# One transformer layer: modulation, several token mixers and a gated feed-forward

A Trainium2 kernel in raw Bass, and a series of changes to it. Each change is traced through the code, then its result is given.

The weights arrive as unit pairs that the sync engine loads into four `raw` slots; for each unit the scalar engine writes the high part `whi`, gpsimd writes the low part `wlo`, and the tensor engine multiplies. In the eight-block projection loop, tensor step n uses unit 20 + n and then runs the side work `beside(n)`, while the scalar engine at step n makes unit 24 + n before its own `beside(n)`. `unit_hi`, `unit_ready` and `unit_used` tie these engines together, and `used(u)` shows that the last one stands `SPLIT` = 4 ahead of the units consumed. The same sync queue carries modulation tiles, eight to a quarter, through four `modw` slots: from quarter 8 on, the vector engine accumulates a quarter with `mod_step`, as in `add_mod`, the tensor engine sums it in `sum_columns`, and `finish_mod` adds the bias into `modc`. `mod_landed`, `mod_used`, `mod_summed` and `mod_read` order that path, and from quarter 9 on each quarter's sum follows the preceding quarter's `finish_mod`.

## The inputs

The reference program's inputs, by name, type and shape:

~~~text
x: float32 [1, 512, 2048]
c: float32 [1, 2048]
norm_mix_gain: float32 [1, 2048]
norm_ffn_gain: float32 [1, 2048]
w_mod: float32 [1, 2048, 12288]
b_mod: float32 [1, 12288]
w_in: float32 [1, 2048, 4672]
w_out: float32 [1, 2048, 2048]
pool_w: float32 [1, 4, 128, 128]
pool_scale: float32 [1, 512]
gla_w_gk_up: float32 [1, 16, 256]
gla_b_gk: float32 [1, 256]
gla_norm_gain: float32 [1, 128]
nsa_q_gain: float32 [1, 64]
nsa_k_gain: float32 [1, 3, 64]
nsa_cmp_pos: float32 [1, 2, 32, 64]
nsa_cmp_w1: float32 [1, 2, 2048, 256]
nsa_cmp_w2: float32 [1, 2, 256, 64]
w_ffn_in: float32 [1, 2048, 11264]
w_ffn_out: float32 [1, 5632, 2048]
~~~

## The kernel

This version passes the check below. Parts that the changes do not touch are left out, as marked.

~~~python
from contextlib import ExitStack
import numpy as np
import concourse.bass as bass
from concourse import mybir
P = 128
D = 2048
S = 512
T = S // P
KD = D // P
U = 512
FFN = -(-8 * D // (3 * 256)) * 256
FG = FFN // (4 * P)
H, G, DH = 16, 4, 64
R = H // G
NCMP = 32
CST = 16
LH = 4
LEVELS = (64, 32, 16, 8, 4, 2, 1)
POOL_WINDOWS = (2, 4, 8, 16)
EPS = 1e-6
FAR = 1e30
UNITS_IN = 16 + 4 + 8 * KD
UNITS_OUT = 4 * KD
UNITS_FFN = 2 * KD + 16
UNITS = UNITS_IN + UNITS_OUT + FG * UNITS_FFN
RAW = 8
SPLIT = 4
V_C, V_GMIX, V_GFFN, V_B, V_GKB, V_PSC, V_SLOPE, V_POS, V_END = 0, 16, 32, 48, 144, 146, 150, 166, 198
M_SHA, M_SCA, M_GA, M_SCF, M_SHF, M_GF = 0, 16, 32, 48, 64, 80
R_QG, R_KG, R_GLA, R_END = 0, 64, 256, 384
F32, F32R, U32 = mybir.dt.float32, mybir.dt.float32r, mybir.dt.uint32
ALU = mybir.AluOpType
ACT = mybir.ActivationFunctionType
AX = mybir.AxisListType
class Chain:
    def __init__(self, eng, sem):
        self.eng, self.sem, self.n, self.off = eng, sem, 0, 0
    def __call__(self, ins):
        self.n += 1
        ins.then_inc(self.sem, 1)
        self.eng.wait_ge(self.sem, self.off + self.n)
    def enter(self, i, per):
        self.start, self.per, self.off = self.n, per, i * per
    def leave(self, count):
        assert self.n - self.start == self.per, (self.n - self.start, self.per)
        self.n, self.off = self.start + count * self.per, 0
def layer_kernel(nc, xt, wstream, mstream, vecs, rows, tabs, cmp_tab, up, pool_w, w1, w2, out):
    with ExitStack() as ctx:
        def sem(name):
            return ctx.enter_context(nc.semaphore(name))
# ... lines 51 to 70 left out
        KB = 1024
# ... lines 72 to 158 left out
        ps = ctx.enter_context(nc.psum_tensor("ps", [P, 8, U], F32))
        raw_landed = [sem(f"raw_landed{i}") for i in range(4)]
        mod_landed = [sem(f"mod_landed{i}") for i in range(4)]
        unit_hi, unit_ready, unit_used = sem("unit_hi"), sem("unit_ready"), sem("unit_used")
        dve_steps = sem("dve_steps")
        tile_done, proj_saved = sem("tile_done"), sem("proj_saved")
        x_landed, small_landed = [sem(f"x_landed{i}") for i in range(4)], sem("small_landed")
        act_own, dve_own = sem("act_own"), sem("dve_own")
        sq_ready, sq_summed, var_ready, std_ready = sem("sq_ready"), sem("sq_summed"), sem("var_ready"), sem("std_ready")
        xn_ready = sem("xn_ready")
        cact_ready = sem("cact_ready")
        mod_used, mod_summed, hm_ready = sem("mod_used"), sem("mod_summed"), sem("hm_ready")
        mod_pe, mod_read, hm_full, hm_hi = (sem(n) for n in ("mod_pe", "mod_read", "hm_full", "hm_hi"))
        gla_const, nsa_const, dist_landed = sem("gla_const"), sem("nsa_const"), sem("dist_landed")
        w1_landed, w2_landed = sem("w1_landed"), sem("w2_landed")
        pe_gla, dve_gla, act_gla = sem("pe_gla"), sem("dve_gla"), sem("act_gla")
        lev_e, lev_exp, lev_qk, lev_att, lev_cp = sem("lev_e"), sem("lev_exp"), sem("lev_qk"), sem("lev_att"), sem("lev_cp")
        st_psum, st_ready, kd_psum, kd_saved, o_psum = (sem("st_psum"), sem("st_ready"), sem("kd_psum"),
                                                       sem("kd_saved"), sem("o_psum"))
        o_squared, o_copied, g_silu = sem("o_squared"), sem("o_copied"), sem("g_silu")
        pool_pe, pool_act = sem("pool_pe"), sem("pool_act")
        xs_shift, bd_zeroed, c_saved, c_gt, c_hid, c_hsaved, c_out, c_dve, c_act = (
            sem(n) for n in ("xs_shift", "bd_zeroed", "c_saved", "c_gt", "c_hid", "c_hsaved", "c_out", "c_dve", "c_act"))
        qk_var, qk_std, qk_norm = (sem(n) for n in ("qk_var", "qk_std", "qk_norm"))
        n_qk, n_tr, n_trs = sem("n_qk"), sem("n_tr"), sem("n_trs")
        s_psum, s_saved, p_ready, pt_psum, pt_saved, pv_done = (sem(n) for n in (
            "s_psum", "s_saved", "p_ready", "pt_psum", "pt_saved", "pv_done"))
        cs_psum, cs_ready, cp_ready, cpt_psum, cpt_saved, cpv_done, o_saved = (sem(n) for n in (
            "cs_psum", "cs_ready", "cp_ready", "cpt_psum", "cpt_saved", "cpv_done", "o_saved"))
        m_psum, m_hi, m_lo, mixed = sem("m_psum"), sem("m_hi"), sem("m_lo"), sem("mixed")
        x1_landed, x1_ready, x1_sq, x1_summed, u_ready, f_var, f_std, f_v, f_hi, f_ready = (sem(n) for n in (
            "x1_landed", "x1_ready", "x1_sq", "x1_summed", "u_ready", "f_var", "f_std", "f_v", "f_hi", "f_ready"))
        gate_done, gate_saved, up_saved, h_hi, h_lo, y_done, y_added = (sem(n) for n in (
            "gate_done", "gate_saved", "up_saved", "h_hi", "h_lo", "y_done", "y_added"))
        stored, kz_zeroed = sem("stored"), sem("kz_zeroed")
        block = ctx.enter_context(nc.Block())
        U_LG, U_N, U_OUT, U_FFN = 16, 20, UNITS_IN, UNITS_IN + UNITS_OUT
        @block.sync
        def _(sp):
            def load_units(j, slot, wait=True):
                if wait:
                    sp.wait_ge(unit_ready, 2 * j - 6)
                sp.dma_start(raw[:, 2 * slot:2 * slot + 2, :].rearrange("p a b -> p (a b)"),
                             wstream[bass.ds(j * P, P), :]).then_inc(raw_landed[slot], 16)
            def load_mod(m, slot, wait=True, shared=False):
                if wait:
                    sp.wait_ge(mod_used, m - 3)
                    if shared:
                        sp.wait_ge(mod_pe, m - 3)
                sp.dma_start(modw[:, slot, :], mstream[bass.ds(m * P, P), :]).then_inc(mod_landed[slot], 16)
            sp.dma_start(vec[:, :], vecs).then_inc(small_landed, 16)
            sp.dma_start(ident[:, :], tabs[:, 0:P]).then_inc(small_landed, 16)
            sp.dma_start(ones[:, :], tabs[:, P:2 * P]).then_inc(small_landed, 16)
            for n in range(4):
                sp.dma_start(xT[:, 4 * n:4 * n + 4, :].rearrange("p a b -> p (a b)"),
                             xt[:, 4 * n * S:(4 * n + 4) * S]).then_inc(x_landed[n], 16)
            for m in range(4):
                load_mod(m, m, wait=False)
            for j in range(4):
                load_units(j, j, wait=False)
            with sp.Fori(1, 16) as i:
                for s in range(4):
                    load_mod(4 * i + s, s, shared=True)
            with sp.Fori(0, 13) as i:
                for s in range(4):
                    load_units(4 * i + 4 + s, s)
            load_units(56, 0)
            load_units(57, 1)
            sp.wait_ge(c_hid, 2)
            with sp.Fori(0, 4) as i:
                for s in range(4):
                    load_units(4 * i + 58 + s, (s + 2) % 4)
                    load_mod(8 * i + 64 + 2 * s, 2 * s % 4)
                    load_mod(8 * i + 65 + 2 * s, (2 * s + 1) % 4)
            for j in range(74, 78):
                load_units(j, j % 4)
            with sp.Fori(0, 8) as i:
                for s in range(4):
                    load_mod(4 * i + 96 + s, s)
            with sp.Fori(0, 4) as i:
                for s in range(4):
                    load_units(8 * i + 78 + 2 * s, (2 * s + 2) % 4)
                    load_units(8 * i + 79 + 2 * s, (2 * s + 3) % 4)
                    for e in range(3):
                        load_mod(12 * i + 128 + 3 * s + e, (3 * s + e) % 4)
            for j in range(110, 124):
                load_units(j, j % 4)
                if 112 <= j < 120:
                    load_mod(2 * j - 48, (2 * j - 48) % 4)
                    load_mod(2 * j - 47, (2 * j - 47) % 4)
            with sp.Fori(0, (UNITS // 2 - 124) // 4) as i:
                for s in range(4):
                    load_units(4 * i + 124 + s, s)
            for j in range(124 + (UNITS // 2 - 124) // 4 * 4, UNITS // 2):
                load_units(j, j % 4)
            for d in range(KD):
                sp.wait_ge(y_added, 16 * (FG - 1) + d + 5)
                sp.dma_start(out[d * P:(d + 1) * P, :], x1T[:, d, :]).then_inc(stored, 16)
            sp.wait_ge(stored, 16 * KD)
        @block.gpsimd
        def _(pool):
            def low_parts(first, stop):
                with pool.Fori(first, stop) as i:
                    for r in range(8):
                        s = r % SPLIT
                        pool.wait_ge(unit_hi, 8 * i + r + 1)
                        nc.gpsimd.tensor_tensor(wlo[:, s, :], raw[:, r, :], whi[:, s, :].bitcast(F32),
                                                ALU.subtract).then_inc(unit_ready, 1)
            TT = nc.gpsimd.tensor_tensor
            def low_part(u):
                pool.wait_ge(unit_hi, u + 1)
                TT(wlo[:, u % SPLIT, :], raw[:, u % 8, :], whi[:, u % SPLIT, :].bitcast(F32),
                   ALU.subtract).then_inc(unit_ready, 1)
            low_parts(0, U_OUT // 8)
            for u in range(U_OUT // 8 * 8, U_OUT):
                low_part(u)
            def gains(g):
                q_gain = row[:, R_QG:R_QG + DH].unsqueeze(1).to_broadcast([P, T * R, DH])
                TT(qn[:, :, :].rearrange("p t (r d) -> p (t r) d", d=DH),
                   q_tok[:, bass.ds(g, 1), :, :].rearrange("p g t (r d) -> p (g t r) d", d=DH), q_gain, ALU.mult)
                for b in range(2):
                    k_gain = row[:, R_KG + (1 + b) * DH:R_KG + (2 + b) * DH].unsqueeze(1).to_broadcast([P, T, DH])
                    for a in range(2):
                        ins = TT(kn[:, :, (2 * b + a) * DH:(2 * b + a + 1) * DH], kv_tok[b][:, :, bass.ds(g * DH, DH)],
                                 k_gain, ALU.mult)
                ins.then_inc(n_qk, 1)
            pool.wait_ge(qk_norm, 2)
            pool.wait_ge(c_gt, 32)
            gains(0)
            for u in range(U_OUT, U_OUT + 4):
                low_part(u)
            with pool.Fori(1, G) as g:
                pool.wait_ge(n_tr, 4 * g)
                pool.wait_ge(qk_norm, 3)
                gains(g)
            low_parts((U_OUT + 4) // 8, UNITS // 8)
            for u in range(UNITS // 8 * 8, UNITS):
                low_part(u)
        def used(u):
            return u + SPLIT
        @block.tensor
        def _(pe):
            def passes(acc, xa, xb, wa, wb, x_stationary, first, last):
                for n, (xo, wo) in enumerate(((xa, wa), (xb, wa), (xa, wb))):
                    lhs, rhs = (xo, wo) if x_stationary else (wo, xo)
                    ins = nc.tensor.matmul(acc, lhs, rhs, start=first and n == 0, stop=last and n == 2)
                return ins
            def token_block(u0, xH, xL, nk, bank, free, after, shifted):
                for k in range(nk):
                    s = k % SPLIT
                    pe.wait_ge(unit_ready, u0 + (k + 1))
                    for t in range(T):
# ... lines 311 to 317 left out
                        if t == T - 1:
                            ins.then_inc(unit_used, 1)
                        elif k == nk - 1:
                            ins.then_inc(tile_done, 1)
                    after(k)
            def column_block(u0, xH, xL, free, x_ready, bank, after=None):
                for k in range(KD):
# ... lines 325 to 327 left out
                    for c in range(4):
# ... lines 329 to 333 left out
                        if c == 3:
                            ins.then_inc(unit_used, 1)
                        elif k == KD - 1:
                            ins.then_inc(tile_done, 1)
                    if after is not None:
# ... lines 339 to 354 left out
            def sum_squares(k):
                pe.wait_ge(sq_ready, k + 1)
                nc.tensor.matmul(ps[:, 0, :], ones[:, :], xsq[:, k % 2, :], start=k == 0,
                                 stop=k == KD - 1).then_inc(sq_summed, 1)
            def square_pair(d):
                sum_squares(2 * d)
                sum_squares(2 * d + 1)
            pe.wait_ge(small_landed, 48)
            pe.wait_ge(cact_ready, 1)
            modulate(0, square_pair)
            with pe.Fori(1, 8) as i:
                modulate(i)
            def sum_columns(q, bank):
                pe.wait_ge(mod_used, 8 * q + 8)
                pe.wait_ge(mod_read, q + 1)
                for j in range(4):
                    ins = nc.tensor.matmul(ps[:, bank, j:j + 1], macc[:, j * P:(j + 1) * P], ones[:, 0:1],
                                           start=True, stop=True)
                ins.then_inc(mod_summed, 1)
# ... lines 374 to 457 left out
            def pool_mix(g):
                pe.wait_ge(pool_act, g + 1)
                nc.tensor.matmul(ps[:, 4 + g, :], poolw[:, g * P:(g + 1) * P], poolD[:, g, :],
                                 start=True, stop=True).then_inc(pool_pe, 1)
# ... lines 462 to 475 left out
            def beside(n):
                if n == 0:
                    gate_inputs()
                elif n < 5:
                    level_part(0, n - 1)
                elif 10 <= n < 38:
                    level_part(1 + (n - 10) // 4, (n - 10) % 4)
                elif n == 39:
                    decayed_keys()
                elif 40 <= n < 44:
                    linear_attention(n - 40)
                elif 48 <= n < 52:
                    pool_windows(n - 48)
                elif 52 <= n < 56:
                    pool_mix(n - 52)
                elif 66 <= n < 74:
                    compress(0, 2 * (n - 66))
                elif n == 75:
                    pe.wait_ge(c_hsaved, 1)
                    pe.wait_ge(w2_landed, 16)
                    for m in range(2):
                        ins = nc.tensor.matmul(ps[:, 6, 0:DH], hid[:, m, :], w2s[:, 0, m, :], start=m == 0, stop=m == 1)
                    ins.then_inc(c_out, 1)
                elif n == 78:
                    pe.wait_ge(c_dve, 1)
                    nc.tensor.transpose(ps[:, 7, 0:P], kcn[:, :, :].rearrange("p a b -> p (a b)"),
                                        ident[:, :]).then_inc(c_out, 1)
                elif 79 <= n < 87:
                    compress(1, 2 * (n - 79))
                elif 88 <= n < 92:
                    g = n - 88
                    pe.wait_ge(c_act, g + 1)
                    pe.wait_ge(c_dve, 2)
                    for m in range(2):
                        ins = nc.tensor.matmul(ps[:, 6 + g % 2, 0:DH], hrep[:, m, :], w2s[:, 1, m, :],
                                               start=m == 0, stop=m == 1)
                    ins.then_inc(c_out, 1)
                elif n in (100, 106, 112, 118):
                    if n == 100:
                        pe.wait_ge(c_saved, 1)
                    sum_columns(8 + (n - 100) // 6, 7)
            for i in range(8):
                u0 = U_N + KD * i
                if i == 3:
                    column_block(u0, hmH, hmL, lambda c: (proj_saved, 4 * i + c + 1), lambda k: (hm_ready, KD), 0,
                                 after=lambda k: beside(KD * i + k))
                else:
                    token_block(u0, hmH, hmL, KD, 0, lambda t: (proj_saved, 4 * i + t + 1),
                                after=lambda k: beside(KD * i + k), shifted=i == 4)
            pe.wait_ge(c_saved, 1)
            units = [(t, r, b) for t in range(T) for r in range(R) for b in range(2)]
            NU = len(units)
            with pe.Fori(0, G) as g:
                pe.wait_ge(n_qk, g + 1)
                pe.wait_ge(o_saved, 4 * g + 4)
                for a in range(2):
                    for t in range(T):
                        ins = nc.tensor.transpose(ps[:, a, t * P:(t + 1) * P], qn[:, t, a * P:(a + 1) * P], ident[:, :])
                    ins.then_inc(n_tr, 1)
                for b in range(2):
                    for t in range(T):
                        ins = nc.tensor.transpose(ps[:, 3 + b, t * P:(t + 1) * P], kn[:, t, b * P:(b + 1) * P], ident[:, :])
                    ins.then_inc(n_tr, 1)
                pe.wait_ge(n_trs, 4 * g + 4)
                def scores(n):
                    t, r, b = units[n]
                    if n >= 3:
                        pe.wait_ge(s_saved, 32 * g + (n - 2))
                    if n == 2:
                        pe.wait_ge(mod_read, g + 13)
                    w = (t + 1) * P
                    nc.tensor.matmul(ps[:, n % 3, 0:w], qT[:, r // 2, t * P:(t + 1) * P],
                                     kz[:, 2 * b + r % 2, 0:w], start=True, stop=True).then_inc(s_psum, 1)
                def cmp_scores(t):
                    if t:
                        pe.wait_ge(o_saved, 4 * g + t + 4)
                    for r in range(R):
# ... lines 553 to 575 left out
                def cmp_values(t):
                    pe.wait_ge(cpt_saved, 4 * g + (t + 1))
                    nc.tensor.matmul(ps[:, 7, 256:512], pcT[:, :], bd[:, bass.ds(g, 1), :].rearrange("p a b -> p (a b)"),
                                     start=True, stop=True).then_inc(cpv_done, 1)
# ... lines 580 to 597 left out
                pe.wait_ge(s_saved, 32 * g + 30)
                sum_columns(g + 12, 2)
            pe.wait_ge(o_saved, 20)
            for k in range(4, KD):
# ... lines 602 to 620 left out
            def norm_sum(c):
                pe.wait_ge(x1_sq, c + 1)
                nc.tensor.matmul(ps[:, 7, :], ones[:, :], x1sq[:, c % 2, :], start=c == 0,
                                 stop=c == KD - 1).then_inc(x1_summed, 1)
            for c in range(KD):
# ... lines 626 to 634 left out
                if c in (3, 6, 8, 11, 14):
                    sum_columns({3: 16, 6: 17, 8: 18, 11: 19, 14: 20}[c], 6)
            norm_sum(KD - 1)
            def hf_ready(k):
                return f_ready, k + 1
            for kq in range(4):
                for p in range(3):
                    for b in range(2):
                        n = 6 * kq + 2 * p + b
                        weight_unit(U_FFN + n, n % 4, 2 * p + b, kq, hfH, hfL, KD, hf_ready)
                        if n in (4, 16, 23):
                            sum_columns({4: 21, 16: 22, 23: 23}[n], 6)
            pe.wait_ge(mod_read, 25)
            for b in range(2):
                for kq in range(4):
                    weight_unit(U_FFN + 24 + 4 * b + kq, kq, 6 + b, kq, hfH, hfL, KD)
            def gate_tile(u, n, p):
                pe.wait_ge(gate_saved, n - 1)
                for kq in range(4):
                    weight_unit(u + kq, kq, 2 * (p % 2), kq, hfH, hfL, KD)
            def up_tile(u, n, p):
                pe.wait_ge(up_saved, n - 1)
                for kq in range(4):
                    weight_unit(u + kq, kq, 2 * (p % 2) + 1, kq, hfH, hfL, KD)
            def down_tiles(u, g):
                for d in range(KD):
                    pe.wait_ge(y_added, 16 * g + d + 1)
                    weight_unit(u + d, d % 4, 4 + d % 4, 0, huH, huL, 4,
                                (lambda k: (h_lo, 4 * g + (k + 1))) if d == 0 else None)
            with pe.Fori(0, FG - 1) as j:
                base = U_FFN + 32 + UNITS_FFN * j
                gate_tile(base, 4 * j + 4, 0)
# ... lines 667 to 673 left out
        def _(act):
            A = nc.scalar.activation
            def split(rounds, first, stop):
                for k in range(first, stop):
                    if k % 2 == 0:
                        act.wait_ge(raw_landed[k % 8 // 2], 16 * rounds + 16 * (k // 8 + 1))
                    act.wait_ge(unit_used, 8 * rounds + (k + 1))
                    A(whi[:, k % SPLIT, :], raw[:, k % 8, :], ACT.Copy).then_inc(unit_hi, 1)
# ... lines 682 to 715 left out
            def high(u):
                if u % 2 == 0:
                    act.wait_ge(raw_landed[u % 8 // 2], 16 * (u // 8 + 1))
                act.wait_ge(unit_used, u + 1)
                A(whi[:, u % SPLIT, :], raw[:, u % 8, :], ACT.Copy).then_inc(unit_hi, 1)
            def save_tile(i, t):
# ... lines 722 to 725 left out
                if i == 3:
                    for a in range(2):
                        g = 2 * (t % 2) + a
                        ins = A(xs[0:64, t // 2, g, 0:S], ps[a * 64:(a + 1) * 64, t, :], ACT.Copy)
                elif i < 6:
                    dst = (u_tok, v_tok, g_tok, None, kv_tok[0], kv_tok[1])[i]
                    ins = A(dst[:, t, :], ps[:, t, :], ACT.Copy)
# ... lines 733 to 736 left out
            def compress_hidden(v):
                act.wait_ge(c_hid, v + 1)
                for m in range(2):
                    ins = A(hid[:, m, :], ps[:, 4 + m, 0:P], ACT.Silu)
                ins.then_inc(c_hsaved, 1)
            def repeat_hidden(g):
                for r in range(R):
                    ins = A(hrep[:, :, r * 32:(r + 1) * 32], hid[:, :, g * 32:(g + 1) * 32], ACT.Copy)
                ins.then_inc(c_act, 1)
            def beside(n):
                if n == 0:
                    act.wait_ge(pe_gla, 2)
                    A(gN[:, :, :].rearrange("p a b -> p (a b)"), ps[:, 6, 0:256], ACT.Sigmoid).then_inc(act_gla, 1)
                elif n == 1:
                    act.wait_ge(dve_gla, 2)
                    A(ee[1][:, :, :], ee[0][:, :, :], ACT.Exp).then_inc(act_gla, 1)
                    act.wait_ge(act_gla, 3)
                    A(ee[1][:, :, :], ee[1][:, :, :], ACT.Ln, bias=1.0).then_inc(act_gla, 1)
                elif n in (7, 8, 11, 15, 19, 23, 27):
                    l = {7: 1, 8: 2, 11: 3, 15: 4, 19: 5, 23: 6, 27: 7}[n]
                    act.wait_ge(lev_e, l)
                    A(ee[l % 2][:, :, :], ee[l % 2][:, :, :], ACT.Exp).then_inc(lev_exp, 1)
                elif n == 31:
                    act.wait_ge(lev_e, 8)
                    A(ee[0][:, :, :], ee[0][:, :, :], ACT.Exp)
                    A(elast[:, :, :], elast[:, :, :], ACT.Exp)
                    A(ee[1][:, :, :], bb[1][:, :, :], ACT.Exp).then_inc(lev_exp, 1)
                elif n == 39:
                    act.wait_ge(kd_psum, 1)
                    for m in range(2):
                        A(kdN[:, 2 * m:2 * m + 2, :].rearrange("p a b -> p (a b)"), ps[:, 4 + m, :],
                          ACT.Copy).then_inc(kd_saved, 1)
                elif 40 <= n < 44:
                    t = n - 40
                    act.wait_ge(o_copied, t + 1)
                    A(gsq[:, t, :], v_tok[:, t, :], ACT.Square).then_inc(o_squared, 1)
                    if t == 3:
                        act.wait_ge(o_psum, 4)
                        act.wait_ge(lev_qk, 8)
                        act.dma_start(w1s[:, :, :].rearrange("p a b -> p (a b)"), w1[0]).then_inc(w1_landed, 16)
                elif n == 46:
                    act.wait_ge(var_ready, 2)
                    A(rstd[:, :], ss[:, :], ACT.Sqrt).then_inc(std_ready, 1)
                elif 48 <= n < 52:
                    g = n - 48
                    act.wait_ge(pool_pe, g + 1)
                    A(poolD[:, g, :], ps[:, 4 + g, :], ACT.Copy).then_inc(pool_act, 1)
                    A(g_tok[:, g, :], g_tok[:, g, :], ACT.Silu).then_inc(g_silu, 1)
                elif 52 <= n < 56:
                    g = n - 52
                    act.wait_ge(pool_pe, 5 + g)
                    A(poolT[:, g, :], ps[:, 4 + g, :], ACT.Copy,
                      scale=vec[:, V_PSC + g:V_PSC + g + 1]).then_inc(pool_act, 1)
                    if g == 3:
                        act.dma_start(w2s[:, :, :, :].rearrange("p a b c -> p (a b c)"), w2).then_inc(w2_landed, 16)
                elif n == 74:
                    compress_hidden(0)
                    act.dma_start(w1s[:, :, :].rearrange("p a b -> p (a b)"), w1[1]).then_inc(w1_landed, 16)
                elif n == 76:
                    act.wait_ge(var_ready, 3)
                    A(rstd[:, 0:1], ss[:, 0:1], ACT.Sqrt).then_inc(std_ready, 1)
                elif n == 79:
                    act.wait_ge(c_out, 2)
                    A(kcT[:, :], ps[:, 7, 0:P], ACT.Copy).then_inc(c_dve, 1)
                elif n == 87:
                    compress_hidden(1)
                    act.wait_ge(c_hsaved, 2)
                    repeat_hidden(0)
                elif 88 <= n < 92:
                    g = n - 88
                    act.wait_ge(c_out, 3 + g)
                    act.wait_ge(bd_zeroed, 1)
                    for r in range(R):
                        ins = A(bd[r * 32:(r + 1) * 32, g, r * DH:(r + 1) * DH],
                                ps[r * 32:(r + 1) * 32, 6 + g % 2, 0:DH], ACT.Copy)
                    if g < 3:
                        repeat_hidden(g + 1)
                    else:
                        ins.then_inc(c_saved, 1)
                elif n == 102:
                    act.wait_ge(qk_var, 1)
                    A(rk[:, :, :], rk[:, :, :], ACT.Sqrt).then_inc(qk_std, 1)
                elif n == 120:
                    act.wait_ge(qk_var, 2)
                    A(rq[:, 0, :], rq[:, 0, :], ACT.Sqrt).then_inc(qk_std, 1)
            for i in range(8):
                for k in range(KD):
                    u = U_N + KD * i + k
                    if k == KD - 1:
                        for t in range(3):
                            save_tile(i, t)
                    high(u + 4)
                    if k == KD - 1:
                        save_tile(i, 3)
                    beside(KD * i + k)
            o = 2 * P
            act.dma_start(dist[:, :], tabs[:, o + 20 * P:o + 24 * P]).then_inc(dist_landed, 16)
            act.dma_start(cmpb[:, :, :].rearrange("p a b -> p (a b)"), cmp_tab).then_inc(nsa_const, 16)
            act.wait_ge(qk_var, 3)
            A(rq[:, 1, :], rq[:, 1, :], ACT.Sqrt).then_inc(qk_std, 1)
            units = [(t, r, b) for t in range(T) for r in range(R) for b in range(2)]
            with act.Fori(0, G) as g:
                act.wait_ge(kz_zeroed, 1)
                for a in range(2):
                    half = slice(a * 64, (a + 1) * 64)
                    A(kcg[half, a, :], kcT[half, bass.ds(g * NCMP, NCMP)], ACT.Copy)
                for n in range(2):
                    act.wait_ge(n_tr, 4 * g + n + 1)
                    A(qT[:, n, :], ps[:, n, :], ACT.Copy).then_inc(n_trs, 1)
                for b in range(2):
                    act.wait_ge(n_tr, 4 * g + b + 3)
                    for a in range(2):
                        half = slice(a * 64, (a + 1) * 64)
                        ins = A(kz[half, 2 * b + a, :], ps[half, 3 + b, :], ACT.Copy)
                    ins.then_inc(n_trs, 1)
                def exps(n):
                    t, r, b = units[n]
                    w = (t + 1) * P
                    act.wait_ge(s_saved, 32 * g + (n + 1))
# ... lines 856 to 890 left out
            def square(c):
                act.wait_ge(x1_ready, c + 1)
                if c >= 2:
                    act.wait_ge(x1_summed, c - 1)
                A(x1sq[:, c % 2, :], x1T[:, c, :], ACT.Square).then_inc(x1_sq, 1)
# ... lines 896 to 903 left out
            def hf_high(k):
                act.wait_ge(f_v, k + 1)
                A(hfH[:, k, :], uT[:, k, :], ACT.Identity,
                  bias=modc[:, M_SHF + k:M_SHF + k + 1]).then_inc(f_hi, 1)
            FIRST = (U_FFN + 4) // 8
            def gate_act(n, b):
                act.wait_ge(gate_saved, n)
                act.wait_ge(up_saved, n - 1)
                A(gsil[:, b % 2, :], ps[:, 2 * (b % 2), :], ACT.Silu).then_inc(gate_saved, 1)
            def h_high(n, b):
                act.wait_ge(up_saved, n + 1)
                A(huH[:, b, :], hfull[:, b % 2, :], ACT.Copy).then_inc(h_hi, 1)
# ... lines 916 to 936 left out
            h_high(3, 3)
            with act.Fori(0, FG - 1) as j:
                rounds = 6 * j + (U_FFN + 36) // 8
                split(rounds, 0, 4)
# ... lines 941 to 950 left out
        def _(dve):
            own = Chain(dve, dve_own)
            V = nc.vector
# ... lines 954 to 956 left out
            def mod_step(q, d, e):
# ... lines 958 to 967 left out
                else:
                    ins.then_inc(mod_used, 1)
                    dve.wait_ge(mod_used, 8 * q + (d + 1))
            def add_mod(q):
                for d in range(8):
                    mod_step(q, d, 0)
                    mod_step(q, d, 1)
# ... lines 975 to 990 left out
            dve.wait_ge(cact_ready, 1)
            with dve.Fori(0, 2) as i:
                own.enter(i, 8)
                half_mod(i)
# ... lines 995 to 997 left out
            V.reciprocal(xvar[:, :], xvar[:, :]).then_inc(var_ready, 1)
            with dve.Fori(0, 4) as i:
                own.enter(i, 8)
                half_mod(i + 2)
# ... lines 1002 to 1005 left out
            own.leave(4)
            with dve.Fori(0, 2) as i:
                own.enter(i, 8)
                half_mod(i + 6)
# ... lines 1010 to 1014 left out
            for k in range(KD + 1):
# ... lines 1016 to 1018 left out
                if k:
                    dve.wait_ge(hm_hi, k)
                    V.tensor_tensor(hmL[:, k - 1, :], xT[:, k - 1, :], hmH[:, k - 1, :].bitcast(F32),
                                    ALU.subtract).then_inc(hm_ready, 1)
            def finish_mod(q, bank):
                dve.wait_ge(mod_summed, q + 1)
                V.tensor_tensor(modc[:, bass.ds(32 + 4 * (q - 8), 4)], ps[:, bank, 0:4],
                                vec[:, bass.ds(V_B + 32 + 4 * (q - 8), 4)], ALU.add).then_inc(mod_read, 1)
                dve.wait_ge(mod_read, q + 2)
# ... lines 1028 to 1055 left out
            def halves(a, hs):
                return a.rearrange("p f s -> p (f s)").rearrange("p (n a s) -> p n a s", a=2, s=hs)
# ... lines 1058 to 1127 left out
            own(V.reciprocal(rstd[:, :], rstd[:, :]))
            dve.wait_ge(o_copied, T)
            for t in range(T):
                o = v_tok[:, t, :].rearrange("p (h d) -> p h d", h=LH)
                own(V.tensor_tensor(o, o, rstd[:, 4 * t:4 * t + 4].unsqueeze(2).to_broadcast([P, LH, P]), ALU.mult))
                own(V.tensor_tensor(o, o, row[:, R_GLA:R_GLA + P].unsqueeze(1).to_broadcast([P, LH, P]), ALU.mult))
                dve.wait_ge(g_silu, t + 1)
                V.tensor_tensor(v_tok[:, t, :], v_tok[:, t, :], g_tok[:, t, :], ALU.mult).then_inc(dve_gla, 1)
            dve.wait_ge(pool_act, 8)
            V.memset(bd[:, :, :], 0.0).then_inc(bd_zeroed, 1)
            for c in range(4):
                dve.wait_ge(proj_saved, 17 + c)
                for a in range(2):
                    ins = V.tensor_copy(xs[64:128, c // 2, 2 * (c % 2) + a, 0:S - 1], ps[a * 64:(a + 1) * 64, c, 1:S])
                ins.then_inc(xs_shift, 1)
            dve.wait_ge(xs_shift, 4)
            dve.wait_ge(proj_saved, 20)
            dve.wait_ge(dve_gla, 6)
            for v in range(2):
                if v:
                    dve.wait_ge(c_hid, 1)
                for i in range(16):
                    src = xs[:, v, :, 2 * i:2 * i + 512].rearrange("p g (n s) -> p g n s", s=CST)[:, :, :, 0]
                    V.tensor_scalar(gt[:, i, :].rearrange("p (g n) -> p g n", g=G), src,
                                    vec[:, V_POS + 16 * v + i:V_POS + 16 * v + i + 1], None, ALU.add).then_inc(c_gt, 1)
                if v == 0:
                    dve.wait_ge(c_out, 1)
                    own(V.tensor_copy(kcn[:, 0, :], ps[:, 6, 0:DH]))
                    own(V.tensor_tensor(kcn[:, 1, :], kcn[:, 0, :], kcn[:, 0, :], ALU.mult))
                    own(V.tensor_reduce(ss[:, 0:1], kcn[:, 1, :], AX.X, ALU.add))
                    V.tensor_scalar(ss[:, 0:1], ss[:, 0:1], 1.0 / DH, EPS, ALU.mult, ALU.add).then_inc(var_ready, 1)
                    dve.wait_ge(std_ready, 3)
                    own(V.reciprocal(rstd[:, 0:1], rstd[:, 0:1]))
                    own(V.tensor_scalar(kcn[:, 0, :], kcn[:, 0, :], rstd[:, 0:1], None, ALU.mult))
                    own(V.tensor_tensor(kcn[:, 0, :], kcn[:, 0, :], row[:, R_KG:R_KG + DH], ALU.mult))
                    V.tensor_copy(kcn[:, 1, :], kcn[:, 0, :]).then_inc(c_dve, 1)
            add_mod(8)
            finish_mod(8, 7)
            dve.wait_ge(proj_saved, 28)
            dve.wait_ge(c_hid, 2)
            for b in range(2):
                k_b = kv_tok[b][:, :, 0:G * DH]
                ins = V.tensor_tensor(nsq[:, b * 1024:(b + 1) * 1024].rearrange("p (t c) -> p t c", t=T), k_b, k_b,
                                      ALU.mult)
            own(ins)
            own(V.tensor_reduce(rk[:, :, :].rearrange("p b n -> p (b n)"),
                                nsq[:, :].rearrange("p (n d) -> p n d", d=DH), AX.X, ALU.add))
            V.tensor_scalar(rk[:, :, :], rk[:, :, :], 1.0 / DH, EPS, ALU.mult, ALU.add).then_inc(qk_var, 1)
            dve.wait_ge(qk_std, 1)
            own(V.reciprocal(rk[:, :, :], rk[:, :, :]))
            for b in range(2):
                k_b = kv_tok[b][:, :, 0:G * DH].rearrange("p t (g d) -> p t g d", g=G)
                r_b = rk[:, b, :].rearrange("p (t g) -> p t g", t=T).unsqueeze(3).to_broadcast([P, T, G, DH])
                ins = V.tensor_tensor(k_b, k_b, r_b, ALU.mult)
            ins.then_inc(qk_norm, 1)
            for q in range(9, 12):
                add_mod(q)
                finish_mod(q, 7)
            def normalise_queries(j):
                for t in range(T):
                    dve.wait_ge(proj_saved, 28 + 4 * j + t + 1)
                    q_t = q_tok[:, 2 * j:2 * j + 2, t, :]
                    ins = V.tensor_tensor(nsq[:, :].rearrange("p (g t c) -> p g t c", g=2, t=T)[:, :, t, :], q_t, q_t,
                                          ALU.mult)
                own(ins)
                own(V.tensor_reduce(rq[:, j, :], nsq[:, :].rearrange("p (n d) -> p n d", d=DH), AX.X, ALU.add))
                V.tensor_scalar(rq[:, j, :], rq[:, j, :], 1.0 / DH, EPS, ALU.mult, ALU.add).then_inc(qk_var, 1)
                dve.wait_ge(qk_std, j + 2)
                own(V.reciprocal(rq[:, j, :], rq[:, j, :]))
                own(V.tensor_scalar(rq[:, j, :], rq[:, j, :], -DH ** -0.5, None, ALU.mult))
                q_j = q_tok[:, 2 * j:2 * j + 2, :, :].rearrange("p g t (r d) -> p (g t r) d", d=DH)
                V.tensor_tensor(q_j, q_j, rq[:, j, :].unsqueeze(2).to_broadcast([P, 2 * T * R, DH]),
                                ALU.mult).then_inc(qk_norm, 1)
            normalise_queries(0)
            dve.wait_ge(proj_saved, 36)
            V.memset(kz[:, :, :], 0.0)
            V.memset(kcg[:, :, :], 0.0).then_inc(kz_zeroed, 1)
            V.memset(mc[:, :], 0.0).then_inc(o_saved, 4)
            normalise_queries(1)
            dve.wait_ge(o_saved, 4)
            dve.wait_ge(dist_landed, 16)
            units = [(t, r, b) for t in range(T) for r in range(R) for b in range(2)]
            per = 45
            with dve.Fori(0, G) as g:
                own.enter(g, per)
                for r in range(R):
                    ins = V.tensor_scalar(biasT[:, r, :], dist[:, :], vec[:, bass.ds(V_SLOPE + g * R + r, 1)], None,
                                          ALU.mult)
                own(ins)
                def cmp_soft(t):
                    dve.wait_ge(nsa_const, 16)
                    dve.wait_ge(cs_psum, 4 * g + (t + 1))
# ... lines 1220 to 1228 left out
                def cmp_sum(t):
                    dve.wait_ge(cp_ready, 4 * g + (t + 1))
                    own(V.tensor_reduce(den[:, t, :, 0], pc[:, :].rearrange("p (r n) -> p r n", r=R), AX.X, ALU.add))
                    own(V.tensor_scalar(den[:, t, :, 0], den[:, t, :, 0], 1e-30, None, ALU.max))
# ... lines 1233 to 1266 left out
                combine(T - 1)
                finish_mod(g + 12, 2)
            own.leave(G)
            V.scalar_tensor_tensor(out=acol[:, :], in0=modc[:, M_SCF:M_SCF + 16], scalar=1.0,
# ... lines 1271 to 1275 left out
            def scaled(c):
                dve.wait_ge(x1_ready, c + 1)
                V.tensor_scalar(uT[:, c, :], x1T[:, c, :], acol[:, c:c + 1], None, ALU.mult).then_inc(u_ready, 1)
            dve.wait_ge(x1_landed, 16 * 4)
            for c in range(KD):
# ... lines 1281 to 1285 left out
                for n in range(3 * c, 3 * c + 3):
                    if n % 8 == 0 and n:
                        finish_mod(15 + n // 8, 6)
                    mod_step(16 + n // 8, n % 8, 0)
                    mod_step(16 + n // 8, n % 8, 1)
# ... lines 1291 to 1294 left out
            def hf_value(k):
                V.tensor_tensor(uT[:, k, :], uT[:, k, :], ps[:, 7, :], ALU.mult).then_inc(f_v, 1)
# ... lines 1297 to 1308 left out
            def hidden(n, b, bank):
                dve.wait_ge(gate_saved, n + 1)
                V.tensor_tensor(hfull[:, b % 2, :], gsil[:, b % 2, :], ps[:, bank, :], ALU.mult).then_inc(up_saved, 1)
            def hidden_low(n, b):
                dve.wait_ge(up_saved, n + 1)
                dve.wait_ge(h_hi, n + 1)
                V.tensor_tensor(huL[:, b, :], hfull[:, b % 2, :], huH[:, b, :].bitcast(F32),
                                ALU.subtract).then_inc(h_lo, 1)
            finish_mod(21, 6)
            for q in (22, 23):
                add_mod(q)
                finish_mod(q, 6)
            dve.sem_inc(y_added, 4)
            for p in range(4):
# ... lines 1323 to 1325 left out
            def add_down(g, used_at):
                for d in range(KD):
                    dve.wait_ge(unit_used, used_at + (d + 1))
                    dve.wait_ge(y_added, 16 * g + (d + 4))
                    V.scalar_tensor_tensor(out=x1T[:, d, :], in0=ps[:, 4 + d % 4, :],
                                           scalar=modc[:, M_GF + d:M_GF + d + 1], in1=x1T[:, d, :],
                                           op0=ALU.mult, op1=ALU.add).then_inc(y_added, 1)
            with dve.Fori(0, FG - 1) as j:
                base = used(U_FFN + 32) + UNITS_FFN * j
                add_down(j, base + 4)
# ... lines 1336 to 1364 left out
    def k_tiles(w):
        return w.reshape(-1, P, w.shape[1])
# ... lines 1367 to 1374 left out
    def column_tile(w, c):
        tile = w[:, c * P:(c + 1) * P]
        return tile.reshape(-1, 4, P, P).transpose(0, 2, 1, 3).reshape(-1, P, U)
    gate = [column_tile(w_f, c) for c in range(4 * FG)]
    up = [column_tile(w_f, 4 * FG + c) for c in range(4 * FG)]
    def down(g):
        return np.concatenate([column_tile(w_y[4 * P * g:4 * P * (g + 1)], d) for d in range(KD)])
# ... lines 1382 to 1395 left out
    def cols(v):
        return v.reshape(-1, P).T
# ... lines 1398 to 1410 left out
def kernel(**inputs):
    import concourse.bacc as bacc
    from concourse.bass_utils import run_bass_kernel_spmd
    arrays = {n: np.ascontiguousarray(v) for n, v in lay_out({k: np.asarray(v) for k, v in inputs.items()}).items()}
    nc = bacc.Bacc("TRN2", target_bir_lowering=False, num_devices=1)
    args = {n: nc.dram_tensor("in_" + n, v.shape, mybir.dt.from_np(v.dtype), kind="ExternalInput").ap()
            for n, v in arrays.items()}
    y = nc.dram_tensor("out_y", (D, S), F32, kind="ExternalOutput").ap()
# ... lines 1419 to 1422 left out
~~~

## The check

Each version is built for the chip and then run in the instruction-level simulator with its race detector on. The run must end, and the outputs must be finite and agree with the reference within bounds. A version can fail by a data race (a PSUM bank conflict among them), a semaphore race, a deadlock, NaN or inf, wrong values, a read of memory that it has not written, or a refusal by the build. The simulator fills memory that was never written with NaN and refuses most reads of bytes that still belong to an earlier tile.

## Change 1, to the kernel above

~~~diff
--- before.py
+++ after.py
@@ -193,6 +193,8 @@
         stored, kz_zeroed = sem("stored"), sem("kz_zeroed")
         block = ctx.enter_context(nc.Block())
         U_LG, U_N, U_OUT, U_FFN = 16, 20, UNITS_IN, UNITS_IN + UNITS_OUT
+        MOD_SUMS_IN = (96, 102, 111, 117)
+        MOD_WITH = [range(68 + 28 * i // 20, 68 + 28 * (i + 1) // 20) for i in range(20)]
         @block.sync
         def _(sp):
             def load_units(j, slot, wait=True):
@@ -510,10 +512,10 @@
                         ins = nc.tensor.matmul(ps[:, 6 + g % 2, 0:DH], hrep[:, m, :], w2s[:, 1, m, :],
                                                start=m == 0, stop=m == 1)
                     ins.then_inc(c_out, 1)
-                elif n in (100, 106, 112, 118):
-                    if n == 100:
+                elif n in MOD_SUMS_IN:
+                    if n == MOD_SUMS_IN[0]:
                         pe.wait_ge(c_saved, 1)
-                    sum_columns(8 + (n - 100) // 6, 7)
+                    sum_columns(8 + MOD_SUMS_IN.index(n), 7)
             for i in range(8):
                 u0 = U_N + KD * i
                 if i == 3:
@@ -1161,8 +1163,9 @@
                     own(V.tensor_scalar(kcn[:, 0, :], kcn[:, 0, :], rstd[:, 0:1], None, ALU.mult))
                     own(V.tensor_tensor(kcn[:, 0, :], kcn[:, 0, :], row[:, R_KG:R_KG + DH], ALU.mult))
                     V.tensor_copy(kcn[:, 1, :], kcn[:, 0, :]).then_inc(c_dve, 1)
-            add_mod(8)
-            finish_mod(8, 7)
+            for q in (8, 9):
+                add_mod(q)
+                finish_mod(q, 7)
             dve.wait_ge(proj_saved, 28)
             dve.wait_ge(c_hid, 2)
             for b in range(2):
@@ -1180,7 +1183,7 @@
                 r_b = rk[:, b, :].rearrange("p (t g) -> p t g", t=T).unsqueeze(3).to_broadcast([P, T, G, DH])
                 ins = V.tensor_tensor(k_b, k_b, r_b, ALU.mult)
             ins.then_inc(qk_norm, 1)
-            for q in range(9, 12):
+            for q in (10, 11):
                 add_mod(q)
                 finish_mod(q, 7)
             def normalise_queries(j):
~~~

The change moves the four column sums of modulation quarters 8 to 11 to `MOD_SUMS_IN`, moves quarter 9 ahead of the key normalisation, and defines an unused `MOD_WITH`. Two things are to be checked: whether `load_mod` can deliver each quarter's tiles before the tensor engine stops in its `sum_columns`, and whether `finish_mod(9, 7)` can complete while the scalar engine waits at step 102 for `qk_var`.

The sync loop issues tiles 64 + 2x and 65 + 2x after unit pair 58 + x. The last tiles of quarters 8 to 11 stand behind pairs 61, 65, 69 and 73, whose `sp.wait_ge(unit_ready, 2 * j - 6)` asks for 116, 124, 132 and 140. A tensor engine stopped at step n has used unit 20 + n, so `unit_ready` can reach 25 + n: 121, 127, 136 and 142 at the four new steps. Tiles 76, 84 and 92 need the next quarter begun, and by then pairs to 64, 68 and 72 are loaded, more than steps 96, 102 and 111 use. Every quarter arrives.

The scalar engine runs `high(126)` before its `beside(102)`, so 127 units become ready, and tensor step 102 needs 123. `sum_columns(9, 7)` then finds `mod_used` 80 and, after `finish_mod(8, 7)`, `mod_read` 10; `mod_summed` 10 releases `finish_mod(9, 7)`. Block 3 is awaited as `proj_saved, 17 + c`, so 28 is block 5, saved at step 95. `qk_var` 1 follows and step 102 proceeds.

Verdict: it passes the check.

Result: the version passed the check.

## Change 2, to the kernel above

~~~diff
--- before.py
+++ after.py
@@ -1180,7 +1180,7 @@
                 r_b = rk[:, b, :].rearrange("p (t g) -> p t g", t=T).unsqueeze(3).to_broadcast([P, T, G, DH])
                 ins = V.tensor_tensor(k_b, k_b, r_b, ALU.mult)
             ins.then_inc(qk_norm, 1)
-            for q in range(9, 12):
+            for q in (10, 11):
                 add_mod(q)
                 finish_mod(q, 7)
             def normalise_queries(j):
~~~

The change makes the vector engine's loop after the key normalisation run over quarters 10 and 11 instead of 9 to 11. Two things are to be checked: whether every quarter that `sum_columns` handles has a matching `add_mod` and `finish_mod`, so that all of `modc` is written, and whether `mod_used` and `mod_read` still reach the counts that `sum_columns(9)` and `load_mod` wait for.

`sum_columns(8 + (n - 100) // 6, 7)` handles quarters 8, 9, 10 and 11 at steps 100, 106, 112 and 118. The vector engine now runs `add_mod(8)`, then 10 and 11, so quarter 9 has neither `add_mod` nor `finish_mod`. Columns 36 to 39 of `modc`, part of `M_GA`, would stay unwritten. That second fault needs the run to go on, and it stops earlier.

After quarter 8, `mod_used` stands at 72. The sync engine loads tiles 72 to 75 and pair 64, then `load_mod` for tile 76 waits for `mod_used` 73, since its slot still holds tile 72. The vector engine, past the key normalisation, enters `add_mod(10)`, whose first tile is 8 * 10 = 80 in slot 0. It waits on `mod_landed[0]` for a load that comes after tile 76 on the sync queue, and it adds to `mod_used` only after reading that tile. Each of the two waits for the other. The tensor engine stops at step 106 for `mod_used` 80, and the scalar engine lacks pair 65: a deadlock.

Verdict: it deadlocks.

Result: the version deadlocked.

~~~text
DeadlockException: Deadlock detected!
simulate(): machine quiescent with 8 timeline(s) still parked — deadlock:
  Core 0: DVE waits for SP, SP waits for DVE.
  The program has branches, so an instruction said to be still to come may never run.
  Core 0: DVE is stuck at I-9080 (TensorScalarPtr, kernel.py:962): mod_landed0 (Sem104) is 304 and must be >= 336. SP I-319 (DMACopy, kernel.py:208) adds 16 on each pass of its loop, and SP is stuck in that loop at I-10613; 9 more instructions would add to it.
  Core 0: SP is stuck at I-10613 (FusedRegOps, just before kernel.py:208): mod_used (Sem127) is 72 and must be >= 73. DVE I-9082 (TensorScalarPtr, kernel.py:964) would add 1, but comes 1 instruction after I-9080, where DVE is stuck; 87 more instructions would add to it.
[cut]
~~~

## Change 3, on top of change 1

~~~diff
--- before.py
+++ after.py
@@ -227,13 +227,12 @@
             load_units(56, 0)
             load_units(57, 1)
             sp.wait_ge(c_hid, 2)
-            with sp.Fori(0, 4) as i:
-                for s in range(4):
-                    load_units(4 * i + 58 + s, (s + 2) % 4)
-                    load_mod(8 * i + 64 + 2 * s, 2 * s % 4)
-                    load_mod(8 * i + 65 + 2 * s, (2 * s + 1) % 4)
-            for j in range(74, 78):
+            for m in range(64, 68):
+                load_mod(m, m % 4)
+            for j in range(58, 78):
                 load_units(j, j % 4)
+                for m in MOD_WITH[j - 58]:
+                    load_mod(m, m % 4)
             with sp.Fori(0, 8) as i:
                 for s in range(4):
                     load_mod(4 * i + 96 + s, s)
~~~

The change loads modulation tiles 64 to 67 before unit pair 58 and spreads tiles 68 to 95 evenly over pairs 58 to 77 by `MOD_WITH`. Two things are to be checked: whether modulation tiles 64 to 67 find their `modw` slots free right after `c_hid` reaches 2, and whether `unit_ready` can reach the count guarding tile 87's unit pair while the tensor engine waits in `sum_columns(10)`.

`load_mod` for tiles 64 to 67 waits for `mod_used` 61 to 64. `half_mod` counts `8 * i + (d + 1)`, so quarter 7 ends at 64, before `add_mod(8)` begins, and the vector engine has finished with all four slots. These loads go through.

`MOD_WITH` gives pair 58 + i the tiles from 68 + 28 * i // 20 on. For i = 14 that is 87 and 88, so quarter 10's last tile follows pair 72, whose load waits for `unit_ready` 138. The tensor engine enters `sum_columns(10, 7)` at step 111 with units up to 131 used. `high(135)` passes there, but `high(136)` waits for `unit_used` 137, which by `used` means unit 132, the unit of step 112. So `unit_hi` and `unit_ready` end at 136.

The circle closes: the tensor engine needs `mod_used` 88 and the vector engine has given 87; it waits on `mod_landed[3]` for tile 87; the sync engine waits at pair 72; gpsimd waits for unit 136's high part; the scalar engine waits for tensor step 112. The kernel deadlocks.

Verdict: it deadlocks.

Result: the version deadlocked.

~~~text
DeadlockException: Deadlock detected!
simulate(): machine quiescent with 10 timeline(s) still parked — deadlock:
  Core 0: PE waits for DVE, DVE waits for SP, SP waits for PL, PL waits for ACT, ACT waits for PE.
  The program has branches, so an instruction said to be still to come may never run.
  Core 0: PE is stuck at I-3327 (EventSemaphore, just before kernel.py:372): mod_used (Sem127) is 87 and must be >= 88. DVE I-9103 (TensorScalarPtr, kernel.py:965) would add 1, but comes 1 instruction after I-9101, where DVE is stuck; 80 more instructions would add to it.
  Core 0: DVE is stuck at I-9101 (TensorScalarPtr, kernel.py:965): mod_landed3 (Sem107) is 336 and must be >= 352. SP I-362 (DMACopy, kernel.py:210) would add 16, but comes 1 instruction after I-360, where SP is stuck; 10 more instructions would add to it.
[cut]
~~~
